# A change to a kernel

A Trainium2 kernel in Tile for eight cores. Each change is traced through the code before it is run; then its result is given, and at the end why.

## The inputs

From the reference program:

~~~python
D_MODEL = 1024
BATCH = 1
SEQ = 1024
DEPTH = 1
CHUNK = 64
MIX_WIDTH = D_MODEL
CONV_CH = MIX_WIDTH // 2
CONV_WIDTH = 31
CONV_GROUPS = 8
HGRN_WIDTH = MIX_WIDTH - CONV_CH
HGRN_HEADS = 4
HGRN_DK = HGRN_WIDTH // HGRN_HEADS
HGRN_DV = HGRN_WIDTH // HGRN_HEADS
IN_COLS = 2 * CONV_CH + 4 * HGRN_WIDTH
D_FF = 4 * D_MODEL
RMS_EPS = 1e-6
GN_EPS = 1e-5
kernel_name = "hymba_conformer_hgrn2_adaln_block"
_first_inputs = setup_float32
_narrow_inputs = setup_float32
~~~

The reference program's inputs, by name, type and shape, before any split over the cores:

~~~text
x: bfloat16 [1, 1024, 1024]
c: bfloat16 [1, 1024]
w_ada: bfloat16 [1, 1024, 6144]
b_ada: bfloat16 [1, 6144]
lb_logits: bfloat16 [2, 512]
g_pre_mix: bfloat16 [1, 1024]
w_in: bfloat16 [1, 1024, 3072]
b_in: bfloat16 [1, 3072]
w_dw: bfloat16 [1, 31, 512]
b_dw: bfloat16 [1, 512]
gn_gain: bfloat16 [1, 512]
gn_bias: bfloat16 [1, 512]
g_hgrn_out: bfloat16 [1, 512]
w_out: bfloat16 [1, 1024, 1024]
g_post_mix: bfloat16 [1, 1024]
g_pre_ffn: bfloat16 [1, 1024]
w_up: bfloat16 [1, 1024, 4096]
w_down: bfloat16 [1, 4096, 1024]
g_post_ffn: bfloat16 [1, 1024]
~~~

## The kernel

This version passes the check below.

~~~python
from contextlib import ExitStack
import numpy as np
import ml_dtypes
import concourse.tile as tile
import concourse.bass as bass
from concourse import mybir
from concourse.libnrt import PhysicalAddress, get_dma_mask_from_physical, logical_to_physical_core_id
from concourse.replica_groups import get_hbm_peer
A = mybir.ActivationFunctionType
OP = mybir.AluOpType
BF = mybir.dt.bfloat16
F32 = mybir.dt.float32
U16 = mybir.dt.uint16
I32 = mybir.dt.int32
ALL = [list(range(8))]
ENG = mybir.EngineType
T = 128
H = 32
W = T + H
NB = 8
def input_shard_spec():
    every = ("core_a", "core_b", "hbm")
    return {"c": (None, every), "w_ada": (None, every, None),
            "w_up": (None, None, "hbm"), "w_down": (None, "hbm", None)}
def kernel(tc, ins, outs):
    nc = tc.nc
    bfnp = ml_dtypes.bfloat16
    consts = np.zeros((128, 512), np.float32)
    consts[:, 0:128] = np.eye(128)
    consts[0:64, 128:192] = 1.0 / 64
    consts[64:128, 192:256] = 1.0 / 64
    consts[:, 256:384] = (np.arange(128)[None, :] >= np.arange(128)[:, None])
    consts[:, 384:512] = consts[:, 0:128] - consts[:, 128:256]
    const_d = nc.inline_tensor(consts.astype(bfnp), name="k_consts")
    rk = np.zeros((8, 128, 17), np.float32)
    for r in range(8):
        rk[r, :, 0] = 0.0 if r == 0 else 1.0
        for j in range(8):
            rk[r, :, 1 + j] = 1.0 if j < r else 0.0
            rk[r, :, 9 + j] = 0.0 if j < r else -1e30
    rank_d = nc.inline_tensor(rk.reshape(1024, 17), name="k_rank")
    with (
        tc.sbuf_pool(name="cst", bufs=1) as cp,
        tc.sbuf_pool(name="wring", bufs=10) as wp,
        tc.tile_pool(name="ps", bufs=8, space=bass.MemoryType.PSUM) as psp,
        tc.manual_schedule(engines={ENG.PE, ENG.Activation, ENG.DVE, ENG.Pool, ENG.SP}),
    ):
        def bank(name, shape=(128, 512), dt=F32):
            return psp.tile(list(shape), dt, name=name, tag="b")
        def sb(name, shape, dt=F32, tag=None):
            return cp.tile(list(shape), dt, name=name, tag=tag or name)
        wada = ins["w_ada"][0]
        crow = sb("crow", [1, 128], BF)
        nc.sync.dma_start(out=crow[:], in_=ins["c"][:, :])
        wa1 = sb("wa1", [128, 2048], BF)
        nc.scalar.dma_start(out=wa1[:], in_=wada[:, 0:2048])
        win = ins["w_in"][0].rearrange("(k p) f -> p k f", p=128)
        COL = {"uv": 0, "ug": 512, "q": 1024, "fl": 1536, "i": 2048, "g": 2560}
        wt = {"ug": wp.tile([128, 8, 512], BF, name="w_ug", tag="w")}
        nc.scalar.preload_act_table_set("natural_log_exp_and_others")
        pid = nc.sync.partition_id()
        ctx = ExitStack()
        mod1 = sb("mod1", [128, 8, 16])
        mod2 = sb("mod2", [128, 8, 32])
        sall = sb("sall", [128, 8, 128], I32)
        sall2 = sb("sall2", [128, 8, 132], I32)
        cc1 = ctx.enter_context(tc.collective(replica_groups=ALL, shared_outs=[mod1[:], mod2[:], sall[:], sall2[:]],
                                             sems=4))
        wdmas = []
        SYNC = mybir.DependencyInfo(mybir.DependencyClass.Sync, mybir.DependencyReason.DATA)
        def wload(dst, src, depth=2, after=None):
            d = nc.sync.dma_start(out=dst, in_=src)
            if after is not None:
                tc.add_manual_dep(d.ins, after.ins.name, SYNC, reason="behind the exchange")
            elif len(wdmas) >= depth:
                tc.add_manual_dep(d.ins, wdmas[-depth].ins.name, SYNC, reason="bounded weight stream")
            wdmas.append(d)
            return d
        xt = sb("xt", [128, 1024], BF)
        nc.sync.dma_start(out=xt[:], in_=ins["x"][0, bass.ds(pid * 128, 128), :])
        xh = sb("xh", [H, 1024], BF)
        nc.sync.dma_start(out=xh[:], in_=ins["x"][0, bass.ds((pid * 128 + 992) % 1024, H), :])
        cst = sb("cst", [128, 512], BF)
        nc.sync.dma_start(out=cst[:], in_=const_d[:, :])
        def load_in(nm, after=None):
            t = wp.tile([128, 8, 512], BF, name="w_" + nm, tag="w")
            wload(t[:], win[:, :, COL[nm]:COL[nm] + 512], after=after)
            wt[nm] = t
        wout = ins["w_out"][0].rearrange("(k p) f -> p k f", p=128)
        wup = ins["w_up"][0].rearrange("(k p) f -> p k f", p=128)
        wdn = ins["w_down"][0].rearrange("(j i p) f -> j p i f", p=128, i=4)
        rkt = sb("rkt", [128, 17])
        nc.sync.dma_start(out=rkt[:], in_=rank_d[bass.ds(pid * 128, 128), :])
        def pload(name, items, eng, t=None, at=0, rows=None):
            t = t or sb(name, [128, 128], BF)
            rows = {} if rows is None else rows
            for nm, ap in items:
                n = ap.shape[0]
                eng.dma_start(out=t[at:at + n, :], in_=ap)
                rows[nm] = (at, at + n)
                at += n
            return t, rows, at
        def pr(nm):
            return ins[nm].rearrange("o (k p) -> (o k) p", p=128)
        wdw = sb("wdw", [31, 512], BF)
        nc.gpsimd.dma_start(out=wdw[:], in_=ins["w_dw"][0])
        pack1, rows1, np1 = pload("pack1", (("b_ada", pr("b_ada")), ("g_pre_mix", pr("g_pre_mix")),
                                            ("lb", pr("lb_logits"))), nc.gpsimd)
        brow = sb("brow", [1, 3584], BF)
        nc.gpsimd.dma_start(out=brow[0:1, 0:3072], in_=ins["b_in"][:, :])
        nc.gpsimd.dma_start(out=brow[0:1, 3072:3584], in_=ins["b_dw"][:, :])
        ident = cst[:, 0:128]
        gmat = cst[:, 128:256]
        cmask = cst[:, 256:384].bitcast(U16)
        cmat = cst[:, 384:512]
        ones_row = sb("ones_row", [1, W], BF)
        nc.vector.memset(ones_row[:], 1.0)
        omat = sb("omat", [128, 128], BF)
        nc.vector.memset(omat[:], 1.0 / 128)
        onesm = sb("onesm", [128, 128], BF)
        nc.vector.memset(onesm[:], 1.0)
        eps6 = sb("eps6", [128, 1])
        nc.vector.memset(eps6[:], 1e-6)
        xneg = sb("xneg", [128, 1])
        xeps = sb("xeps", [128, 1])
        c40 = sb("c40", [128, 1])
        nc.vector.memset(c40[:], 40.0)
        eps5 = sb("eps5", [128, 1])
        nc.vector.memset(eps5[:], 1e-5)
        rmask = sb("rmask", [128, 4, T])
        nc.vector.memset(rmask[:], 1.0)
        nc.vector.memset(rmask[:, :, 0:1], 0.0)
        rss = sb("rss", [128, 2])
        nc.vector.memset(rss[:], 1.0)
        kp = sb("kp", [128, NB, 8, 64], BF, tag="kp8")
        nc.vector.memset(kp[:, 0:4].rearrange("p i c t -> p (i c t)").bitcast(F32), 0.0)
        cps = bank("cps", [128, 1])
        nc.tensor.matmul(cps[:], crow[0:1, :], ones_row[0:1, 0:1], start=True, stop=True)
        ce = sb("ce", [128, 1])
        nc.scalar.activation(ce[:], cps[:], A.Exp, scale=-1.0)
        nc.vector.tensor_scalar(ce[:], ce[:], 1.0, None, op0=OP.add)
        nc.vector.reciprocal(ce[:], ce[:])
        csil = sb("csil", [128, 1], BF)
        nc.vector.tensor_tensor(csil[:], cps[:], ce[:], op=OP.mult)
        jmask = sb("jmask", [128, 4, 8])
        attS = sb("attS", [128, 4, T], BF)
        def warm(n, rhs):
            wps = bank("warm")
            m = rhs.shape[-1]
            for _ in range(n):
                nc.tensor.matmul(wps[:, 0:m], onesm[:], rhs, start=True, stop=True, skip_group_check=True)
        def matvec(w, n, name):
            mp = bank(name, [128, n])
            for f in range(n):
                nc.tensor.matmul(mp[:, f:f + 1], w[:, f * 128:(f + 1) * 128], csil[:], start=True, stop=True)
            ms = sb(name + "_s", [128, n])
            if name == "m1":
                nc.vector.memset(kp[:, 4:8].rearrange("p i c t -> p (i c t)").bitcast(F32), 0.0)
                nc.vector.memset(attS[:], 0.0)
                nc.vector.memset(jmask[:], 1.0)
                nc.vector.memset(jmask[:, :, 0:1], 0.0)
            return ms, nc.vector.tensor_copy(ms[:], mp[:])
        warm(5, onesm[:])
        m1, m1i = matvec(wa1, 16, "m1")
        warm(3, wa1[:, 0:512])
        def gather(dst, src, i):
            cc1.remote_dma_broadcast_einops(dst[:], src[:], remote_sem=cc1.sems[i], repeat="R p f -> S p R f")
            cc1.wait_inc(cc1.sems[i], 16, acquire=[dst[:]])
        gather(mod1, m1, 0)
        pack2, rows2, np2 = pload("pack2", tuple((nm, pr(nm)) for nm in ("g_pre_ffn", "g_post_mix", "g_post_ffn")),
                                  nc.gpsimd)
        wload(wt["ug"][:, :, 0:256], win[:, :, COL["ug"]:COL["ug"] + 256], after=m1i)
        wload(wt["ug"][:, :, 256:512], win[:, :, COL["ug"] + 256:COL["ug"] + 512])
        for nm in ("uv", "fl", "i", "q"):
            load_in(nm)
        wa2 = wp.tile([128, 4096], BF, name="wa2", tag="w")
        wload(wa2[:], wada[:, 2048:6144])
        ups, dns, wo = [], [], []
        def load_up(j):
            t = wp.tile([128, 8, 512], BF, name=f"up{j}", tag="w")
            wload(t[:], wup[:, :, j * 512:(j + 1) * 512])
            ups.append(t)
        def load_dn(j, after=None):
            t = wp.tile([128, 4, 1024], BF, name=f"dn{j}", tag="w")
            wload(t[:], wdn[j], after=after)
            dns.append(t)
        def rstd(ssq, n, inv, eps, name):
            t = sb(name, [128, 1])
            nc.scalar.activation(t[0:n], ssq[0:n], A.Ln, bias=eps[0:n], scale=inv)
            nc.scalar.activation(t[0:n], t[0:n], A.Exp, scale=-0.5)
            return t
        junk = sb("junk", [128, 1024], BF)
        junk3 = sb("junk3", [H, 1024], BF, tag="cum")
        def ttr(out, a, acc):
            nc.vector.tensor_tensor_reduce(out, a, a, 1.0, 0.0, OP.mult, OP.add, acc)
        KO2 = (0, 2, 1, 3, 4, 6, 5, 7)
        ttr(junk[:], xt[:], rss[:, 0:1])
        nc.scalar.activation(junk3[:], xh[:], A.Square, accum_out=rss[0:H, 1:2])
        rs = sb("rs", [128, 2])
        nc.scalar.activation(rs[:], rss[:], A.Ln, bias=eps6[:], scale=1.0 / 1024)
        nc.scalar.activation(rs[:], rs[:], A.Exp, scale=-0.5)
        par = {}
        def unpack(pk, rows, n):
            pps = bank("pps", [128, n], BF)
            nc.tensor.transpose(pps[:], pk[0:n, :], ident[0:n, 0:n])
            pt = sb(f"par{n}", [128, n])
            nc.vector.tensor_copy(pt[:], pps[:])
            for nm, (x0, x1_) in rows.items():
                par[nm] = pt[:, x0:x1_]
        def P(nm, i=None):
            return par[nm] if i is None else par[nm][:, i:i + 1]
        unpack(pack1, rows1, np1)
        wdp = bank("wdp", [128, 4, 32], BF)
        for c in range(4):
            nc.tensor.transpose(wdp[:, c, 0:31], wdw[:, c * 128:(c + 1) * 128], ident[0:31, 0:31])
        wdT16 = sb("wdT16", [128, 4, 31], BF)
        nc.vector.tensor_copy(wdT16[:], wdp[:, :, 0:31])
        wd = sb("wd", [128, 4, 31, 128], BF)
        def build_wd(eng, c, js=range(0, 31, 8)):
            for j0 in js:
                n = min(8, 31 - j0)
                if eng is nc.gpsimd:
                    eng.affine_select(out=wd[:, c, j0:j0 + n], in_=wdT16[:, c, j0:j0 + n, None].to_broadcast([128, n, 128]),
                                      compare_op=OP.is_equal, fill=0.0, base=0, pattern=[[0, n], [-1, 128]],
                                      channel_multiplier=1)
                else:
                    eng.tensor_tensor(wd[:, c, j0:j0 + n], ident[:, None, :].to_broadcast([128, n, 128]),
                                      wdT16[:, c, j0:j0 + n, None].to_broadcast([128, n, 128]), op=OP.mult)
        dgx = sb("dgx", [128, 128], BF)
        nc.vector.tensor_scalar(dgx[:], ident, rs[:, 0:1], None, op0=OP.mult)
        dgh = sb("dgh", [H, H], BF)
        nc.vector.tensor_scalar(dgh[:], ident[0:H, 0:H], rs[0:H, 1:2], None, op0=OP.mult)
        build_wd(nc.gpsimd, 0)
        pack2, rows2, np2 = pload("pack2", tuple((nm, pr(nm)) for nm in ("gn_gain", "gn_bias", "g_hgrn_out")),
                                  nc.gpsimd, pack2, np2, rows2)
        build_wd(nc.gpsimd, 1)
        build_wd(nc.gpsimd, 2)
        gps = [bank(f"gps{i}", [128, 2, W]) for i in range(2)]
        vps = [bank(f"vps{i}", [128, 2, W]) for i in range(2)]
        def bias_cm(nm, c, out, n, first, last=False):
            o = COL[nm] + c * 128
            nc.tensor.matmul(out, brow[0:1, o:o + 128], ones_row[0:1, 0:n], start=first, stop=last,
                             skip_group_check=True)
        warm(2, wa1[:, 0:512])
        xps = [bank(f"xps{g}", [128, 2, W]) for g in range(4)]
        for k in range(8):
            nc.tensor.matmul(xps[k // 2][:, k % 2, H:W], xt[:, k * 128:(k + 1) * 128], dgx[:], start=(k % 2 == 0),
                             stop=True, skip_group_check=True)
        for k in range(8):
            nc.tensor.matmul(xps[k // 2][:, k % 2, 0:H], xh[:, k * 128:(k + 1) * 128], dgh[:], start=False,
                             stop=True, skip_group_check=True)
        hT = sb("hT", [128, 8, W], BF)
        def modulate():
            modv = sb("modv", [128, 16])
            nc.vector.tensor_reduce(modv[:], mod1[:].rearrange("p r f -> p f r"), mybir.AxisListType.X, OP.add)
            am = sb("am", [128, 8])
            nc.vector.scalar_tensor_tensor(am[:], modv[:, 8:16], 1.0, P("b_ada")[:, 8:16], op0=OP.add, op1=OP.add)
            nc.vector.tensor_tensor(modv[:, 0:8], modv[:, 0:8], P("b_ada")[:, 0:8], op=OP.add)
            nc.vector.tensor_tensor(am[:], am[:], P("g_pre_mix"), op=OP.mult)
            for k in KO2:
                if k // 2 % 2 == 0:
                    nc.vector.tensor_scalar(hT[:, k, :], xps[k // 2][:, k % 2, :], am[:, k:k + 1], modv[:, k:k + 1],
                                            op0=OP.mult, op1=OP.add)
                else:
                    nc.scalar.activation(hT[:, k, :], xps[k // 2][:, k % 2, :], A.Identity, bias=modv[:, k:k + 1],
                                         scale=am[:, k:k + 1])
        def proj_cm(nm, c, out, n):
            for k in range(8):
                nc.tensor.matmul(out, wt[nm][:, k, c * 128:(c + 1) * 128], hT[:, k, W - n:W],
                                 start=False, stop=(k == 7), skip_group_check=True)
        modulate()
        lbm = sb("lbm", [128, 4])
        nc.vector.tensor_tensor(lbm[:], P("lb")[:, 0:4], P("lb")[:, 4:8], op=OP.max)
        lbe = sb("lbe", [128, 2, 4])
        nc.vector.tensor_tensor(lbe[:, 0, :], P("lb")[:, 0:4], lbm[:], op=OP.subtract)
        nc.vector.tensor_tensor(lbe[:, 1, :], P("lb")[:, 4:8], lbm[:], op=OP.subtract)
        lbl = sb("lbl", [128, 4])
        nc.vector.tensor_copy(lbl[:], lbe[:, 1, :])
        nc.scalar.activation(lbe[:], lbe[:], A.Exp)
        nc.vector.tensor_tensor(lbm[:], lbe[:, 0, :], lbe[:, 1, :], op=OP.add)
        lom = sb("lom", [128, 4])
        nc.scalar.activation(lom[:], lbm[:], A.Ln)
        nc.vector.reciprocal(lbm[:], lbm[:])
        lb = sb("lb", [128, 4])
        nc.vector.tensor_tensor(lb[:], lbe[:, 0, :], lbm[:], op=OP.mult)
        nc.vector.tensor_tensor(lom[:], lbl[:], lom[:], op=OP.subtract)
        build_wd(nc.vector, 3, (0, 8, 16))
        def negexp(e, z):
            nc.scalar.activation(e, z, A.Relu, bias=c40[:])
            nc.scalar.activation(e, e, A.Exp, scale=-1.0, bias=c40[:])
        def lnexp(e):
            nc.scalar.activation(e, e, A.Ln, bias=1.0)
            nc.scalar.activation(e, e, A.Exp, scale=-1.0)
        ue = [sb("ue0", [128, 2, W], F32, tag="xh"), sb("ue1", [128, 2, W])]
        u = sb("u", [128, 4, W], BF)
        for i in range(2):
            for k in KO2:
                for c in (2 * i, 2 * i + 1):
                    nc.tensor.matmul(gps[i][:, c % 2, :], wt["ug"][:, k, c * 128:(c + 1) * 128], hT[:, k, :],
                                     start=(k == 0 and c % 2 == 0), stop=False, skip_group_check=True)
            for c in (2 * i, 2 * i + 1):
                bias_cm("ug", c, gps[i][:, c % 2, :], W, False, True)
            negexp(ue[i][:], gps[i][:])
            lnexp(ue[i][:])
        fps = [bank(f"fps{i}", [128, 2, T]) for i in range(2)]
        for c in range(4):
            bias_cm("fl", c, fps[c // 2][:, c % 2, :], T, c % 2 == 0)
        yps = [bank(f"yps{i}", [128, 2, T]) for i in range(2)]
        for c in range(4):
            nc.tensor.matmul(yps[c // 2][:, c % 2, :], brow[0:1, 3072 + c * 128:3200 + c * 128], ones_row[0:1, 0:T],
                             start=(c % 2 == 0), stop=False, skip_group_check=True)
        def conv(c, js=range(31)):
            for j in js:
                nc.tensor.matmul(yps[c // 2][:, c % 2, :], wd[:, c, j, :], u[:, c, 2 + j:2 + j + T], start=False,
                                 stop=(j == 30), skip_group_check=True)
        for c in range(4):
            bias_cm("uv", c, vps[c // 2][:, c % 2, :], W, c % 2 == 0)
        warm(3, cst[:, 0:384])
        for c in range(4):
            proj_cm("uv", c, vps[c // 2][:, c % 2, :], W)
            if c % 2:
                i = c // 2
                nc.vector.tensor_tensor(u[:, 2 * i:2 * i + 2, :], vps[i][:], ue[i][:], op=OP.mult)
                nc.vector.tensor_scalar(u[:, 2 * i:2 * i + 2, 0:H], u[:, 2 * i:2 * i + 2, 0:H], rkt[:, 0:1], None,
                                        op0=OP.mult)
        conv(0, range(0, 10))
        fe = sb("fe", [128, 4, T], F32, tag="fe")
        lf = sb("lf", [128, 4, T], F32, tag="lf")
        fr1 = sb("fr1", [128, 4, T], F32, tag="fr1")
        cum = sb("cum", [128, 4, T])
        ck = sb("ck", [128, 4, T], F32, tag="wa1")
        kdec = sb("kdec", [128, 4, T], BF)
        cl = sb("cl", [128, 4])
        hv = [slice(0, 2), slice(2, 4)]
        def fl_max(i):
            nc.vector.tensor_scalar(ck[:, hv[i], :], fps[i][:], -20.0, None, op0=OP.max)
        def fl_log(i):
            nc.scalar.activation(fe[:, hv[i], :], ck[:, hv[i], :], A.Exp, scale=-1.0)
            for h in (2 * i, 2 * i + 1):
                nc.scalar.activation(lf[:, h, :], fe[:, h, :], A.Ln, bias=1.0, scale=lb[:, h:h + 1])
            nc.scalar.activation(fr1[:, hv[i], :], fe[:, hv[i], :], A.Ln, bias=1.0)
        def fl_cum(i):
            nc.vector.tensor_tensor(lf[:, hv[i], :], lf[:, hv[i], :], fr1[:, hv[i], :], op=OP.subtract)
            nc.gpsimd.tensor_tensor(ck[:, hv[i], :], ck[:, hv[i], :], fr1[:, hv[i], :], op=OP.add)
            nc.vector.tensor_tensor_scan(cum[:, hv[i], :].rearrange("p h t -> p (h t)"),
                                         rmask[:, hv[i], :].rearrange("p h t -> p (h t)"),
                                         lf[:, hv[i], :].rearrange("p h t -> p (h t)"), 0.0, OP.mult, OP.add)
            nc.vector.tensor_tensor(cl[:, hv[i]], cum[:, hv[i], T - 1], lom[:, hv[i]], op=OP.add)
            (nc.gpsimd, nc.vector)[i].tensor_tensor(ck[:, hv[i], :], ck[:, hv[i], :], cum[:, hv[i], :], op=OP.add)
        def fl_dec(i):
            for h in (2 * i, 2 * i + 1):
                nc.scalar.activation(kdec[:, h, :], ck[:, h, :], A.Exp, scale=-1.0, bias=cl[:, h:h + 1])
        for c in range(4):
            proj_cm("fl", c, fps[c // 2][:, c % 2, :], T)
        fl_max(0)
        fl_log(0)
        fl_max(1)
        fl_log(1)
        fl_cum(0)
        conv(0, range(10, 31))
        ips = bank("ips", [128, 512])
        nc.tensor.matmul(ips[:], ones_row[0:1, 0:T], brow[0:1, COL["i"]:COL["i"] + 512], start=True, stop=False)
        for k in range(8):
            nc.tensor.matmul(ips[:], hT[:, k, H:W], wt["i"][:, k, :], start=False, stop=(k == 7))
        v = sb("v", [128, 512], BF)
        fl_dec(0)
        nc.scalar.activation(v[:], ips[:], A.Copy)
        fl_cum(1)
        fl_dec(1)
        cr = sb("cr", [128, 4, 16])
        crc = cr[:].rearrange("p h (c i) -> p (h c) i", c=2)
        nc.vector.tensor_tensor(cr[:], cum[:].rearrange("p h (n b) -> p h n b", b=8)[:, :, :, 3],
                                lom[:, :, None].to_broadcast([128, 4, 16]), op=OP.add)
        cm = sb("cm", [128, 4])
        nc.vector.tensor_tensor(cm[:], cum[:, :, 63], lom[:], op=OP.add)
        spk = [sb("spk0", [128, 128], I32), sb("spk1", [128, 132], I32)]
        nc.gpsimd.tensor_copy(spk[1][:, 128:132].bitcast(F32), cum[:, :, T - 1])
        kdp = [bank(f"kdp{i}", [128, 2, 128], BF) for i in range(2)]
        kdT = sb("kdT", [128, 4, 128], BF)
        sps = [bank(f"sps{i}", [128, 2, 128]) for i in range(2)]
        def st_transpose(i):
            for h in range(2):
                nc.tensor.transpose(kdp[i][:, h, :], kdec[:, 2 * i + h, :], ident)
            nc.vector.tensor_copy(kdT[:, hv[i], :], kdp[i][:])
        def st_mm(i):
            for h in range(2):
                nc.tensor.matmul(sps[i][:, h, :], kdT[:, 2 * i + h, :], v[:, (2 * i + h) * 128:(2 * i + h + 1) * 128],
                                 start=True, stop=True)
            return nc.scalar.activation(spk[i][:, 0:128].bitcast(BF), sps[i][:].rearrange("p h v -> p (h v)"), A.Copy)
        conv(1, range(0, 8))
        st_transpose(0)
        conv(1, range(8, 16))
        st_mm(0)
        conv(1, range(16, 24))
        st_transpose(1)
        conv(1, range(24, 31))
        unpack(pack2, rows2, np2)
        ckc = ck[:].rearrange("p h (c t) -> p (h c) t", c=2)
        cumb = cum[:].rearrange("p h (n b) -> p (h n) b", b=8)
        kd_ = {}
        def kdif(i):
            n = 8 * (i + 1)
            kd_[i] = cp.tile([128, 8, 64], F32, name=f"kdif{i}", tag="kdif", bufs=3)
            nc.gpsimd.tensor_tensor(kd_[i][:, :, 0:n], crc[:, :, i:i + 1].to_broadcast([128, 8, n]),
                                    ckc[:, :, 0:n], op=OP.subtract)
        def kexp(i):
            n = 8 * (i + 1)
            nc.scalar.activation(kp[:, i, :, 0:n], kd_[i][:, :, 0:n], A.Exp)
        d2 = sb("d2", [128, 64, 8])
        dd = sb("dd", [128, 4, T])
        for i in range(4):
            kdif(i)
        gather(sall, spk[0], 1)
        kdif(4)
        for i in range(3):
            kexp(i)
        spk_i = st_mm(1)
        gather(sall2, spk[1], 3)
        load_in("g", after=spk_i)
        yb0 = sb("yb0", [128, 2, T], BF)
        nc.vector.tensor_copy(yb0[:], yps[0][:])
        nc.vector.tensor_tensor(d2[:], cumb, cumb[:, :, 3:4].to_broadcast([128, 64, 8]), op=OP.subtract)
        build_wd(nc.vector, 3, (24,))
        cvT = sb("cvT", [128, 4, T], BF, tag="kdT")
        yb, yd, ysq, yr, mps, vrs = ({} for _ in range(6))
        yb[0] = yb0
        def gn_copy(i):
            yb[i] = sb(f"yb{i}", [128, 2, T], BF)
            nc.vector.tensor_copy(yb[i][:], yps[i][:])
        def gn_center(i):
            mps[i] = bank(f"mps{i}", [128, 2, T])
            nc.tensor.matmul(mps[i][:].rearrange("p c t -> p (c t)"), cmat, yb[i][:].rearrange("p c t -> p (c t)"),
                             start=True, stop=True)
        def gn_sq(i):
            ysq[i] = sb(f"ysq{i}", [128, 2, T], BF)
            if i == 0:
                nc.scalar.activation(ysq[i][:], mps[i][:], A.Square)
            else:
                nc.scalar.activation(ysq[i][:], mps[i][:], A.Square)
        def gn_var(i):
            vrs[i] = bank(f"vrs{i}", [128, 2, T])
            nc.tensor.matmul(vrs[i][:].rearrange("p c t -> p (c t)"), gmat, ysq[i][:].rearrange("p c t -> p (c t)"),
                             start=True, stop=True)
        def gn_rs1(i):
            yr[i] = sb(f"yr{i}", [128, 2, T])
            nc.scalar.activation(yr[i][:], vrs[i][:], A.Ln, bias=eps5[:])
        def gn_rs2(i):
            nc.scalar.activation(yr[i][:], yr[i][:], A.Exp, scale=-0.5)
        def gn_gain(i):
            yd[i] = sb(f"yd{i}", [128, 2, T], F32, tag=f"yd{i}")
            for c in range(2):
                nc.vector.scalar_tensor_tensor(yd[i][:, c, :], mps[i][:, c, :], P("gn_gain", 2 * i + c), yr[i][:, c, :],
                                               op0=OP.mult, op1=OP.mult)
            for c in range(2):
                nc.vector.tensor_scalar(yd[i][:, c, :], yd[i][:, c, :], P("gn_bias", 2 * i + c), -40.0,
                                        op0=OP.add, op1=OP.max)
        def gn_exp(i):
            nc.scalar.activation(yr[i][:], yd[i][:], A.Exp, scale=-1.0)
        def gn_out(i):
            nc.gpsimd.tensor_tensor(cvT[:, hv[i], :], yd[i][:], yr[i][:], op=OP.mult)
        qe = sb("qe", [128, 4, T], F32, tag="qe")
        qf = sb("qf", [128, 4, T], BF)
        qx = sb("qx", [128, 4, T], BF)
        ab = sb("ab", [128, 4, T], BF)
        q2 = sb("q2", [128, 4, T], BF)
        qps = [bank(f"qps{i}", [128, 2, T]) for i in range(2)]
        for c in range(4):
            bias_cm("q", c, qps[c // 2][:, c % 2, :], T, c % 2 == 0)
        kexp(3)
        nc.scalar.activation(q2[:].rearrange("p h t -> p (h t)"), d2[:].rearrange("p n b -> p (n b)"), A.Exp)
        def q_clamp(i):
            nc.vector.tensor_scalar(qe[:, hv[i], :], qps[i][:], -40.0, None, op0=OP.max)
        def q_act(i, n):
            f, b, sc = ((A.Exp, 0.0, -1.0), (A.Ln, 1.0, 1.0), (A.Exp, 0.0, -1.0))[n]
            return nc.scalar.activation(qe[:, hv[i], :], qe[:, hv[i], :], f, bias=b, scale=sc)
        def q_mul(i):
            nc.vector.tensor_tensor(qf[:, hv[i], :], qps[i][:], qe[:, hv[i], :], op=OP.mult)
            nc.vector.tensor_tensor(q2[:, hv[i], :], q2[:, hv[i], :], qf[:, hv[i], :], op=OP.mult)
        for c in range(2):
            proj_cm("q", c, qps[0][:, c % 2, :], T)
        q_clamp(0)
        m2, _ = matvec(wa2, 32, "m2")
        kdif(5)
        kdif(6)
        gather(mod2, m2, 2)
        kdif(7)
        nc.gpsimd.tensor_tensor(dd[:, :, 64:128], cum[:, :, 64:128], cum[:, :, 63:64].to_broadcast([128, 4, 64]),
                                op=OP.subtract)
        nc.gpsimd.tensor_tensor(dd[:, :, 0:64], cm[:, :, None].to_broadcast([128, 4, 64]), ck[:, :, 0:64],
                                op=OP.subtract)
        gn_center(0)
        qe_i = q_act(0, 0)
        for c in range(2):
            t = wp.tile([128, 8, 512], BF, name=f"wo{c}", tag="w")
            wload(t[:], wout[:, :, c * 512:(c + 1) * 512], after=qe_i if c == 0 else None)
            wo.append(t)
        load_up(0)
        gn_sq(0)
        q_act(0, 1)
        kexp(4)
        q_act(0, 2)
        kexp(5)
        for c in range(2, 4):
            proj_cm("q", c, qps[1][:, c % 2, :], T)
        q_clamp(1)
        gn_var(0)
        q_act(1, 0)
        q_mul(0)
        kexp(6)
        q_act(1, 1)
        nc.scalar.activation(qx[:], cum[:], A.Exp)
        q_act(1, 2)
        ldec = sall2[:, :, 128:132].bitcast(F32)
        lm = sb("lm", [128, 4, 8])
        lp = sb("lp", [128, 4, 8])
        nc.vector.tensor_tensor(lm[:], ldec.rearrange("p j h -> p h j"),
                                rkt[:, None, 1:9].to_broadcast([128, 4, 8]), op=OP.mult)
        nc.vector.tensor_tensor_scan(lp[:].rearrange("p h j -> p (h j)"), jmask[:].rearrange("p h j -> p (h j)"),
                                     lm[:].rearrange("p h j -> p (h j)"), 0.0, OP.mult, OP.add)
        nc.vector.tensor_tensor(lm[:], lp[:, :, 7:8].to_broadcast([128, 4, 8]), lp[:], op=OP.subtract)
        nc.vector.tensor_tensor(lm[:], lm[:], rkt[:, None, 9:17].to_broadcast([128, 4, 8]), op=OP.add)
        nc.scalar.activation(lm[:], lm[:], A.Exp)
        kexp(7)
        q_mul(1)
        nc.scalar.activation(ab[:, :, 64:128], dd[:, :, 64:128], A.Exp)
        nc.scalar.activation(ab[:, :, 0:64], dd[:, :, 0:64], A.Exp)
        nc.vector.tensor_tensor(qx[:], qx[:], qf[:], op=OP.mult)
        gn_rs1(0)
        gn_rs2(0)
        nc.vector.tensor_tensor(ab[:, :, 64:128], ab[:, :, 64:128], qf[:, :, 64:128], op=OP.mult)
        conv(2)
        conv(3)
        mod2v = sb("mod2v", [128, 32])
        mb = sb("mb", [128, 32])
        gsb = sb("gsb", [128, 16], BF)
        af = sb("af", [128, 8])
        bfv = mb[:, 8:16]
        def modvec():
            nc.vector.tensor_reduce(mod2v[:], mod2[:].rearrange("p r f -> p f r"), mybir.AxisListType.X, OP.add)
            nc.vector.tensor_tensor(mb[:], mod2v[:], P("b_ada")[:, 16:48], op=OP.add)
            nc.vector.tensor_tensor(gsb[:, 0:8], mb[:, 0:8], P("g_post_mix"), op=OP.mult)
            nc.vector.tensor_tensor(gsb[:, 8:16], mb[:, 24:32], P("g_post_ffn"), op=OP.mult)
            nc.vector.scalar_tensor_tensor(af[:], mb[:, 16:24], 1.0, P("g_pre_ffn"), op0=OP.add, op1=OP.mult)
        gsT = sb("gsT", [16, 128], BF)
        def gate_rows(i, gp):
            for k in range(8):
                nc.tensor.matmul(gp[k // 4][:, k % 4 * 128:k % 4 * 128 + 128],
                                 ident[0:16, 8 * i + k:8 * i + k + 1].to_broadcast([16, 128]), gsT[:],
                                 start=(k % 4 == 0), stop=True, skip_group_check=True)
        gjt = {}
        def gscale(j, eng):
            gj = gjt[j] = cp.tile([128, 4, 128], BF, name=f"gj{j}", tag="gj", bufs=7)
            for i, sa in enumerate((sall, sall2)):
                sj = sa[:, j, 0:128].bitcast(BF).rearrange("p (h v) -> p h v", h=2)
                if eng is nc.scalar:
                    for h in range(2):
                        nc.scalar.activation(gj[:, 2 * i + h, :], sj[:, h, :], A.Copy, scale=lm[:, 2 * i + h, j:j + 1])
                else:
                    eng.tensor_tensor(gj[:, hv[i], :], sj, lm[:, hv[i], j:j + 1].to_broadcast([128, 2, 128]),
                                      op=OP.mult)
        ggp = [bank(f"ggp{i}", [128, 2, T]) for i in range(2)]
        ge = sb("ge", [128, 4, T], F32, tag="fe")
        for c in range(4):
            bias_cm("g", c, ggp[c // 2][:, c % 2, :], T, c % 2 == 0)
        proj_cm("g", 0, ggp[0][:, 0, :], T)
        gn_copy(1)
        gn_center(1)
        gn_sq(1)
        proj_cm("g", 1, ggp[0][:, 1, :], T)
        gscale(0, nc.vector)
        gscale(6, nc.vector)
        nc.vector.tensor_scalar(ge[:, hv[0], :], ggp[0][:], -40.0, None, op0=OP.max)
        nc.scalar.activation(ge[:, hv[0], :], ge[:, hv[0], :], A.Exp, scale=-1.0)
        gn_gain(0)
        for j in (1, 3, 5, 2, 4):
            gscale(j, nc.gpsimd)
        aps_ = bank("aps", [128, 4, T])
        for h in range(4):
            for c in range(2):
                for i in range(NB):
                    t0 = c * 64 + 8 * i
                    nc.tensor.matmul(aps_[c * 64:c * 64 + 64, h, t0:t0 + 8], kp[:, i, h * 2 + c, :],
                                     q2[:, h, t0:t0 + 8], start=True, stop=True)
            nc.tensor.matmul(aps_[0:64, h, 64:128], ab[:, h, 0:64], ab[:, h, 64:128], start=True, stop=True)
            if h == 0:
                gn_var(1)
                gn_rs1(1)
                nc.scalar.activation(ge[:, hv[0], :], ge[:, hv[0], :], A.Ln, bias=1.0)
                gn_rs2(1)
        gsp = bank("gsp", [16, 128], BF)
        ops_ = [bank(f"ops{i}", [128, 2, T]) for i in range(2)]
        y1 = [None, bank("y11"), bank("y12")]
        y1[0] = bank("y10")
        oms = [bank(f"oms{i}", [128, 2, T]) for i in range(2)]
        gtmp = [bank(f"gtm_p{c}") for c in range(2)]
        for c in range(2, 4):
            proj_cm("g", c, ggp[1][:, c % 2, :], T)
        nc.vector.copy_predicated(attS[0:64], cmask[0:64, None, :].to_broadcast([64, 4, T]), aps_[0:64])
        nc.vector.copy_predicated(attS[64:128, :, 64:128], cmask[64:128, None, 64:128].to_broadcast([64, 4, 64]),
                                  aps_[64:128, :, 64:128])
        gn_gain(1)
        nc.vector.tensor_scalar(ge[:, hv[1], :], ggp[1][:], -40.0, None, op0=OP.max)
        gn_exp(0)
        nc.scalar.activation(ge[:, hv[0], :], ge[:, hv[0], :], A.Exp, scale=-1.0)
        lnexp(yr[0][:])
        gn_out(0)
        gn_exp(1)
        nc.scalar.activation(ge[:, hv[1], :], ge[:, hv[1], :], A.Exp, scale=-1.0)
        h2p = sb("h2p", [128, 8, T], BF, tag="qe")
        yrecv = sb("yrecv", [128, 1024], BF, tag="dd")
        ocol = (slice(0, 256), slice(256, 512), slice(512, 1024))
        obig = sb("oall", [128, 8192], BF, tag="wd")
        nc.gpsimd.memset(obig[:].bitcast(F32), 0.0)
        oall = [obig[:, 8 * c.start:8 * c.stop].rearrange("p (r f) -> p r f", r=8) for c in ocol]
        ctx.close()
        fin = tc.collective(replica_groups=ALL, shared_outs=[h2p[:], yrecv[:]] + oall, sems=5)
        cc = ctx.enter_context(fin)
        osq = sb("osq", [128, 4, T], BF, tag="kdec")
        hgT = sb("hgT", [128, 4, T], BF, tag="ab")
        orr = sb("orr", [128, 4, T], F32, tag="fr1")
        og = sb("og", [128, 4, T], F32, tag="lf")
        y1c = [slice(0, 512), slice(512, 768), slice(768, 1024)]
        def yproj(c, ks):
            for k in ks:
                src = cvT[:, k, :] if k < 4 else hgT[:, k - 4, :]
                w = wo[0][:, k, :] if c == 0 else wo[1][:, k, 256 * (c - 1):256 * c]
                nc.tensor.matmul(y1[c][:, 0:w.shape[-1]], src, w, start=(k == 0), stop=(k == 7))
        for i in range(2):
            for n, j in enumerate((0, 1, 3, 5, 2, 4, 6)):
                for h in (2 * i, 2 * i + 1):
                    nc.tensor.matmul(ops_[i][:, h % 2, :], gjt[j][:, h, :], qx[:, h, :], start=(n == 0 and h % 2 == 0),
                                     stop=False, skip_group_check=True)
            for h in (2 * i, 2 * i + 1):
                nc.tensor.matmul(ops_[i][:, h % 2, :], v[:, h * 128:(h + 1) * 128], attS[:, h, :],
                                 start=False, stop=True, skip_group_check=True)
            nc.scalar.activation(osq[:, hv[i], :], ops_[i][:], A.Square)
            if i == 0:
                lnexp(yr[1][:])
                gn_out(1)
                nc.scalar.activation(ge[:, hv[1], :], ge[:, hv[1], :], A.Ln, bias=1.0)
            else:
                modvec()
                nc.scalar.activation(ge[:, hv[1], :], ge[:, hv[1], :], A.Exp, scale=-1.0)
            for h in (2 * i, 2 * i + 1):
                nc.vector.scalar_tensor_tensor(ge[:, h, :], ggp[i][:, h % 2, :], P("g_hgrn_out", h), ge[:, h, :],
                                               op0=OP.mult, op1=OP.mult)
            nc.vector.tensor_tensor(og[:, hv[i], :], ops_[i][:], ge[:, hv[i], :], op=OP.mult)
        def o_norm(i):
            nc.tensor.matmul(oms[i][:].rearrange("p c t -> p (c t)"), omat[:],
                             osq[:, hv[i], :].rearrange("p c t -> p (c t)"), start=True, stop=True)
            nc.scalar.activation(orr[:, hv[i], :], oms[i][:], A.Ln, bias=eps6[:])
        o_norm(0)
        yproj(0, range(2))
        o_norm(1)
        yproj(0, range(2, 4))
        gtm = sb("gtm", [128, 1024], F32)
        for i in range(2):
            nc.scalar.activation(orr[:, hv[i], :], orr[:, hv[i], :], A.Exp, scale=-0.5)
            nc.vector.tensor_tensor(hgT[:, hv[i], :], og[:, hv[i], :], orr[:, hv[i], :], op=OP.mult)
        yproj(1, range(4))
        nc.tensor.transpose(gsp[:], gsb[:], ident)
        nc.vector.tensor_copy(gsT[:], gsp[:])
        yproj(2, range(4))
        gate_rows(0, gtmp)
        nc.vector.tensor_copy(gtm[:, 0:512], gtmp[0][:])
        nc.scalar.activation(gtm[:, 512:1024], gtmp[1][:], A.Copy)
        for c in range(3):
            yproj(c, range(4, 8))
        s2 = sb("s2", [128, 12])
        x1 = sb("x1", [128, 1024], F32, tag="kp8")
        half = [slice(0, 512), slice(512, 1024)]
        tmp = sb("tmp", [128, 1024], BF, tag="cum")
        junk4 = sb("junk4", [128, 2, 512], BF, tag="d2")
        def ysquare(c):
            nc.scalar.activation(junk[:, y1c[c]], y1[c][:, 0:y1c[c].stop - y1c[c].start], A.Square, scale=1.0 / 32,
                                 accum_out=s2[:, c:c + 1])
        def ygate(c):
            nc.vector.tensor_tensor(tmp[:, y1c[c]], y1[c][:, 0:y1c[c].stop - y1c[c].start], gtm[:, y1c[c]], op=OP.mult)
        def dot(a, b, acc, j, scale=1.0, init=0.0):
            nc.vector.tensor_tensor_reduce(junk4[:, j, :], a, b, scale, init, OP.mult, OP.add, acc)
        gtfp = [bank(f"gtf_p{c}") for c in range(2)]
        gate_rows(1, gtfp)
        warm(11, cst[:, 0:384])
        ygate(0)
        ysquare(0)
        nc.scalar.activation(junk[:, half[0]], tmp[:, half[0]], A.Square, accum_out=s2[:, 3:4])
        dot(tmp[:, half[0]], xt[:, half[0]], s2[:, 5:6], 0, 2.0)
        nc.gpsimd.tensor_scalar(xneg[:], rss[:, 0:1], -1.0, None, op0=OP.mult)
        nc.gpsimd.tensor_scalar(xeps[:], rss[:, 0:1], 1.0 / 1024, 1e-6, op0=OP.mult, op1=OP.add)
        ygate(1)
        ysquare(1)
        ygate(2)
        ysquare(2)
        nc.gpsimd.tensor_scalar(s2[:, 8:9], s2[:, 0:1], s2[:, 1:2], 1e-6, op0=OP.add, op1=OP.add)
        rm = sb("rm", [128, 1])
        nc.scalar.activation(rm[:], s2[:, 2:3], A.Ln, bias=s2[:, 8:9])
        nc.scalar.activation(rm[:], rm[:], A.Exp, scale=-0.5)
        dot(tmp[:, half[1]], xt[:, half[1]], s2[:, 6:7], 1, 2.0, s2[:, 5:6])
        dot(tmp[:, half[1]], tmp[:, half[1]], s2[:, 4:5], 0, 1.0, s2[:, 3:4])
        nc.vector.scalar_tensor_tensor(s2[:, 7:8], s2[:, 4:5], rm[:], s2[:, 6:7], op0=OP.mult, op1=OP.add)
        nc.vector.tensor_scalar(s2[:, 7:8], s2[:, 7:8], rm[:], xneg[:], op0=OP.mult, op1=OP.max)
        rf = rstd(s2[:, 7:8], 128, 1.0 / 1024, xeps, "rf")
        dgf = sb("dgf", [128, 128], BF)
        dgr = sb("dgr", [128, 128], BF, tag="dgx")
        nc.vector.tensor_scalar(dgf[:], ident, rf[:, 0:1], None, op0=OP.mult)
        nc.vector.tensor_scalar(dgr[:], ident, rf[:, 0:1], rm[:, 0:1], op0=OP.mult, op1=OP.mult)
        hps = [bank(f"hps{g}", [128, 2, T]) for g in range(4)]
        for g in range(4):
            for n, (src, dg) in enumerate(((xt, dgf), (tmp, dgr))):
                for k in (2 * g, 2 * g + 1):
                    nc.tensor.matmul(hps[g][:, k % 2, :], src[:, k * 128:(k + 1) * 128], dg[:],
                                     start=(n == 0 and k % 2 == 0), stop=(n == 1), skip_group_check=True)
        for j in range(1, 4):
            load_up(j)
        load_dn(0)
        h2 = sb("h2", [128, 8, T], BF, tag="rmask")
        for k in KO2:
            if k // 2 % 2 == 0:
                nc.vector.tensor_scalar(h2[:, k, :], hps[k // 2][:, k % 2, :], af[:, k:k + 1], bfv[:, k:k + 1],
                                        op0=OP.mult, op1=OP.add)
            else:
                nc.scalar.activation(h2[:, k, :], hps[k // 2][:, k % 2, :], A.Identity, bias=bfv[:, k:k + 1],
                                     scale=af[:, k:k + 1])
        gtf = sb("gtf", [128, 1024], F32, tag="wa1")
        for c in range(2):
            gtf_i = nc.scalar.activation(gtf[:, half[c]], gtfp[c][:], A.Copy)
        def to_neighbour(dst, src, sem):
            for arm in tc.SwitchCoreId([ENG.Pool], n=128):
                peer = get_hbm_peer(arm.pa)
                cc.remote_dma(dst[:], src[:], remote_sem=sem, pid=peer.peer_pid, routing_id=peer.peer_routing_id,
                              dma_engine_mask=peer.peer_dma_mask)
            cc.wait_inc(sem, 16, acquire=[dst[:]])
        to_neighbour(h2p, h2, cc.sems[3])
        nc.gpsimd.tensor_tensor(x1[:], tmp[:], rm[:, 0:1].to_broadcast([128, 1024]), op=OP.mult)
        nc.gpsimd.tensor_tensor(x1[:], x1[:], xt[:], op=OP.add)
        for j in range(1, 4):
            load_dn(j, gtf_i if j == 1 else None)
        hids = [sb(f"hid{i}", [128, 16, T], BF, tag=("sall", "sall2")[i]) for i in range(2)]
        hidO, hidP = hids
        def up(j, src, hid, name):
            p = bank(f"{name}{j}", [128, 4, T])
            for n, k in enumerate(KO2):
                for i in range(4):
                    nc.tensor.matmul(p[:, i, :], ups[j][:, k, i * 128:(i + 1) * 128], src[:, k, :],
                                     start=(n == 0 and i == 0), stop=(n == 7), skip_group_check=True)
            rl = cp.tile([128, 4, T], F32, name=f"rl{name}{j}", tag="kdif", bufs=3)
            nc.vector.tensor_scalar(rl[:], p[:], 0.0, None, op0=OP.max)
            nc.scalar.activation(hid[:, 4 * j:4 * j + 4, :], rl[:], A.Square)
        up(0, h2, hidO, "upo")
        up(1, h2, hidO, "upo")
        up(2, h2, hidO, "upo")
        up(3, h2, hidO, "upo")
        for j in range(4):
            up(j, h2p, hidP, "upp")
        yp = [bank(f"yp{c}") for c in range(2)]
        ysend = sb("ysend", [128, 1024], BF, tag="d2")
        for c in range(2):
            for i in range(16):
                nc.tensor.matmul(yp[c][:], hidP[:, i, :], dns[i // 4][:, i % 4, c * 512:(c + 1) * 512],
                                 start=(i == 0), stop=(i == 15))
            if c == 0:
                nc.scalar.activation(ysend[:, half[c]], yp[c][:], A.Copy)
            else:
                nc.vector.tensor_copy(ysend[:, half[c]], yp[c][:])
        to_neighbour(yrecv, ysend, cc.sems[4])
        y2 = [bank(f"y2{c}") for c in range(3)]
        y2c = [slice(0, 512), slice(512, 896), slice(896, 1024)]
        tmp2 = sb("tmp2", [128, 1024], F32, tag="gtm")
        s3 = sb("s3", [128, 4])
        for c in range(3):
            n = y2c[c].stop - y2c[c].start
            for i in range(16):
                nc.tensor.matmul(y2[c][:, 0:n], hidO[:, i, :], dns[i // 4][:, i % 4, y2c[c]], start=(i == 0), stop=False)
            nc.tensor.matmul(y2[c][:, 0:n], ident, yrecv[:, y2c[c]], start=False, stop=True)
            nc.scalar.activation(junk[:, y2c[c]], y2[c][:, 0:n], A.Square, scale=1.0 / 32, accum_out=s3[:, c:c + 1])
            if c == 1:
                nc.vector.tensor_scalar(s3[:, 3:4], s3[:, 0:1], s3[:, 1:2], 1e-6, op0=OP.add, op1=OP.add)
            nc.vector.tensor_tensor(tmp2[:, y2c[c]], y2[c][:, 0:n], gtf[:, y2c[c]], op=OP.mult)
        ro = sb("ro", [128, 1])
        nc.scalar.activation(ro[:], s3[:, 2:3], A.Ln, bias=s3[:, 3:4])
        nc.scalar.activation(ro[:], ro[:], A.Exp, scale=-0.5)
        ob = sb("ob", [128, 1024], BF, tag="fe")
        for c in ocol:
            nc.vector.scalar_tensor_tensor(ob[:, c], tmp2[:, c], ro[:, 0:1], x1[:, c], op0=OP.mult, op1=OP.add)
        for arm in tc.SwitchCoreId([ENG.Pool], n=256):
            lg = arm.logical
            chip = [logical_to_physical_core_id(lg - lg % 8 + r, arm.node_id_4 & 1, trn_type="TRN2")
                    for r in range(8)]
            dst = PhysicalAddress.from_phys(chip[0])
            for c in range(3):
                cc.remote_dma(oall[c][:, lg % 8, :], ob[:, ocol[c]], remote_sem=cc.sems[c], pid=dst.pnc,
                              routing_id=dst.rid, dma_engine_mask=get_dma_mask_from_physical(arm.pa.phys, chip[0]))
            if lg % 8 == 0:
                n = sum(bin(get_dma_mask_from_physical(p, chip[0])).count("1") for p in chip)
                for c in range(3):
                    cc.wait_inc(cc.sems[c], n, acquire=[oall[c]])
        ctx.close()
        outv = outs[0][0].rearrange("(r p) f -> p r f", p=128)
        for c in range(3):
            (nc.sync, nc.scalar, nc.sync)[c].dma_start(out=outv[:, :, ocol[c]], in_=oall[c])
~~~

## The check

Each version is built for the chip and then run in the instruction-level simulator with its race detector on. The run must end, and the outputs must be finite and agree with the reference within bounds. A version can fail by a data race, a semaphore race, a deadlock, NaN or inf, wrong values, a read of memory that it has not written, or a refusal by the build. The simulator fills memory that was never written with NaN and refuses most reads of bytes that still belong to an earlier tile. Tile gives a tile its slot at its first write; tiles of one tag take their slots in the order in which the code first writes them, while other ready work may be reordered; a deadlock over slots is found when the kernel is built.

## Change 1, to the kernel above

~~~diff
--- before.py
+++ after.py
@@ -610,7 +610,6 @@
         yrecv = sb("yrecv", [128, 1024], BF, tag="dd")
         ocol = (slice(0, 256), slice(256, 512), slice(512, 1024))
         obig = sb("oall", [128, 8192], BF, tag="wd")
-        nc.gpsimd.memset(obig[:].bitcast(F32), 0.0)
         oall = [obig[:, 8 * c.start:8 * c.stop].rearrange("p (r f) -> p r f", r=8) for c in ocol]
         ctx.close()
         fin = tc.collective(replica_groups=ALL, shared_outs=[h2p[:], yrecv[:]] + oall, sems=5)
@@ -637,6 +636,7 @@
             if i == 0:
                 lnexp(yr[1][:])
                 gn_out(1)
+                nc.gpsimd.memset(obig[:].bitcast(F32), 0.0)
                 nc.scalar.activation(ge[:, hv[1], :], ge[:, hv[1], :], A.Ln, bias=1.0)
             else:
                 modvec()
@@ -651,15 +651,16 @@
             nc.scalar.activation(orr[:, hv[i], :], oms[i][:], A.Ln, bias=eps6[:])
         o_norm(0)
         yproj(0, range(2))
+        yproj(1, range(2))
         o_norm(1)
         yproj(0, range(2, 4))
+        nc.tensor.transpose(gsp[:], gsb[:], ident)
+        nc.vector.tensor_copy(gsT[:], gsp[:])
         gtm = sb("gtm", [128, 1024], F32)
         for i in range(2):
             nc.scalar.activation(orr[:, hv[i], :], orr[:, hv[i], :], A.Exp, scale=-0.5)
             nc.vector.tensor_tensor(hgT[:, hv[i], :], og[:, hv[i], :], orr[:, hv[i], :], op=OP.mult)
-        yproj(1, range(4))
-        nc.tensor.transpose(gsp[:], gsb[:], ident)
-        nc.vector.tensor_copy(gsT[:], gsp[:])
+        yproj(1, range(2, 4))
         yproj(2, range(4))
         gate_rows(0, gtmp)
         nc.vector.tensor_copy(gtm[:, 0:512], gtmp[0][:])
~~~

### Trace

1. The diff, hunk by hunk.
   - Hunk 1 removes `nc.gpsimd.memset(obig[:].bitcast(F32), 0.0)`, which stood before `ctx.close()` and `fin = tc.collective(...)`. It touches `obig`, tag "wd", 16384 bytes per partition, Pool.
   - Hunk 2 places the same memset in the i == 0 branch, after `gn_out(1)` and inside the open collective.
   - Hunk 3 issues `yproj(1, range(2))` between the `o_norm` calls. It moves the `gsp` transpose and `gsT` copy ahead of the `hgT` products, and leaves `yproj(1, range(2, 4))` in the old place. It touches banks y11, oms1 and gsp, tag "b".

2. Hunk 3, accumulation. `start=(k == 0)` and `stop=(k == 7)` still occur once each in y1[1]: k=0,1, then 2,3, then 4..7. Writes between them go to oms1, y10, gsp, y12 and gate banks, which are other tiles. k=0,1 read `cvT` from `gn_out(0)`, issued earlier on Pool, and `wo[1][:, 0:2, 0:256]`, already loaded. The sum is unchanged.

3. Do the banks still turn over? First writes were ops0, ops1, oms0, y10, oms1, y11, gsp, y12; now they are ops0, ops1, oms0, y10, y11, oms1, gsp, y12. Even with ggp0, ggp1, ops0 and ops1 all held, adding oms0, y10, y11 and oms1 makes 8. The ninth, gsp, needs a release. The ggp and ops banks have last readers in the i loop: the Square, the `ge` scalar_tensor_tensor and the `og` product, all issued before gsp. None needs gsp or y11. The slot cycle does not form.

4. Can the moved `gsT` copy stall Vector for ever? It waits for PE's transpose, which needs `gsb` from `modvec()`, earlier on Vector. PE ahead of it needs osq from ACT and cvT[2:4] from `gn_out(1)` on Pool. Nothing there needs `hgT`; the first use is `yproj(c, range(4, 8))`. The gsT copy converts bf16 PSUM to SBUF as before. No deadlock follows.

5. The memset's own slot and neighbours on Pool. `wd` is last read by conv(3), issued earlier on PE. h2p and yrecv are also handed to `tc.collective` with no earlier local write, so an unwritten shared_out is an accepted form. The memset follows `gn_out(1)` and precedes `xneg`. Every byte of obig is still zeroed before the output DMA, so cores other than 0 would not read the earlier tile's bytes.

6. What orders the memset against peers? obig's three views are `oall`, listed in `shared_outs=[h2p[:], yrecv[:]] + oall`. Entering a collective announces these buffers to the peers, which wait for its ready signals. Before the change, the memset precedes `cc = ctx.enter_context(fin)`, so readiness follows the zeroes. Now entry precedes the memset, and readiness covers only the slot's earlier users.

7. Can a peer's write then meet the memset without an edge? Every core runs `cc.remote_dma(oall[c][:, lg % 8, :], ...)` towards chip[0]. With lg % 8 = 0 the write is core 0's own, not a peer's. With lg % 8 = 1, the HBM peer may gain an order through `to_neighbour`, since core 0 sends h2 after its memset and core 1 waits on sems[3]. With lg % 8 = 4, the exchange is with core 5; nothing from core 0 after its memset reaches it. The same holds for 2, 3, 5, 6 and 7.

8. Do other signals close the gap? The gathers on cc1 ended before the memset. sems[3] and sems[4] pair HBM neighbours only. sems[0..2] are waited on by core 0 after the writes. The `wait_inc(..., acquire=[oall[c]])` orders later reads on core 0, not the memset against an incoming write. Distance in time is large, with the whole feed-forward between, but distance is not an order. The Trainium skill's big-picture page says engines are independent and synchronise only through semaphores. Core 4's write into rows [:, 4, :] and core 0's Pool memset of the same bytes are thus two unordered writes.

9. Weighing: hunk 3 holds. The fault found is a local write into a shared buffer after it is offered to peers; six of the seven remote senders have no edge to it. If it escaped the detector, values would probably be right, because the memset is early. One uncertainty is that the collective's exact point of signalling is not printed. The forecast is a data race on oall.

Verdict before the run: it fails with a data race (chance of passing: 23 in 100).

### Result

The version failed with a data race.

~~~text
concourse.bass_interp.WorkerRaceCondition: Worker process crashed during simulation: 1 (exit code 1)
Worker 1 raised bass_rust.RaceCondition: Multi-core race on oall_986: prior op issued by core 0, current op issued by core 3 (detected on core 0)
WRITE(oall_986) without proper synchronization with prior op WRITE(oall_986) which is core 0 Pool instruction #56, but this WRITE is only synchronized with core 0 Pool instructions through #43.
Prior Instruction I-1013 :  PL Memset wait:S[DMAHOSTGEN1_88]>=32 out=[dt.float32@oall_986_set:[[4096, 128], [1, 4096]]] mode=Const constant=0  layer=timed_kernel
Current Instruction I-1870 :  PL RemoteDMAHostgenTriggerAnt wait:S[monotonic_255]>=R[Pool_monotonic_255_cnt] out=[dt.bfloat16@oall_986_set+768:[[8192, 128], [1, 256]]] in=[dt.bfloat16@ob_1841_set:[[1024, 128], [1, 256]]] local_sem_update=SyncUpdate(sync_type='semaphore', id=109, ant_name='DMAHOSTGEN0_88', update_mode='sem-add-imm', update_value=16, update_reg=None) dma_engine_masks=[65535] alu_ops=[0] n_srcs=[1] n_dsts=[1] dst_core_ids=[4] dst_routing_ids=[0] dst_write_sems=[105] dst_write_sem_names=['collective_4_88'] src_core_ids=[256] src_read_sems=[256] src_read_sem_names=['']  layer=timed [cut]
Prior Instruction Traceback:
File "kernel.py", line 639, in kernel
nc.gpsimd.memset(obig[:].bitcast(F32), 0.0)
Current Instruction Traceback:
File "kernel.py", line 792, in kernel
cc.remote_dma(oall[c][:, lg % 8, :], ob[:, ocol[c]], remote_sem=cc.sems[c], pid=dst.pnc,
~~~

## Trying a fix

Steps 6 to 8 found this. Core 3's c=0 write starts at 3*256 = 768, inside the bytes zeroed by core 0's memset, Pool #56; that write is ordered only through #43. The memset must precede `cc = ctx.enter_context(fin)`, whose readiness then covers it.

~~~diff
--- before.py
+++ after.py
@@ -611,4 +611,5 @@
         ocol = (slice(0, 256), slice(256, 512), slice(512, 1024))
         obig = sb("oall", [128, 8192], BF, tag="wd")
+        nc.gpsimd.memset(obig[:].bitcast(F32), 0.0)
         oall = [obig[:, 8 * c.start:8 * c.stop].rearrange("p (r f) -> p r f", r=8) for c in ocol]
         ctx.close()
@@ -637,5 +638,4 @@
                 lnexp(yr[1][:])
                 gn_out(1)
-                nc.gpsimd.memset(obig[:].bitcast(F32), 0.0)
                 nc.scalar.activation(ge[:, hv[1], :], ge[:, hv[1], :], A.Ln, bias=1.0)
             else:
~~~

The memset again precedes the offer of the buffers, so every peer's write is ordered after the zeroes, as in the passing kernel. The two early `yproj(1)` matmuls and the earlier gate transpose stay. Their bank order already built, and the memset waits only for `conv(3)`, which stands ahead of them on PE. The remaining risk is a second race that the first report hid; nothing in the tensor reordering suggests one, so a pass is expected. Chance of passing: 95 in 100.

The patched version passed the check.

The run confirms that the race on `oall` is gone with the whole of hunk 3 in place; the patched version was not run on a chip. The patch cures the fault but gives up the memset's later place on Pool. The forecast's "the memset waits only for `conv(3)`" is not shown: in the failing run the late memset carried a wait on `DMAHOSTGEN1_88`, and the waits of the patched version are not printed. The patched version is the first kernel with hunk 3 alone.

## Why change 1 failed

The deciding rule: a buffer in `shared_outs` may be written by peers once the collective is entered, and a local write made after entry must be ordered with each sender's write: by a later signal that reaches the sender, directly or through another core, or by a wait for the sender's write. It is read from the code and the two runs. Before the change, `cc = ctx.enter_context(fin)` came after the zeroes. On a chip the late memset would very likely give right values (not run), but no signal guarantees it.

The trace in hindsight. The forecast was right, and by the real cause. Steps 6 to 8 decided it: readiness given at entry, the memset after it, and no later signal from core 0 to cores 2 to 7. The message names one of those six.

Recounted: 8192 × 2 = 16384 bytes; ggp0, ggp1, ops0, ops1, oms0, y10, y11 and oms1 make 8 banks; six of seven remote senders lack an edge.

Step 6 rested on an unprinted detail, what entry signals; the failing run shows that the moved memset is not covered, and the patched version's pass shows that one before entry is. Step 7's order for core 1 is neither confirmed nor denied. The pass of the patched version, which keeps hunk 3, bears out steps 2 to 4: the sum, the bank turnover and the Vector queue hold.

To carry over. When a local fill of a buffer listed in `shared_outs` is moved past the collective's entry, check each remote sender for a signal from the owner that comes after the fill and reaches the sender before its write, directly or through another core. A neighbour exchange that no other core's signal carries further orders only that neighbour.
